# Encoder block with two attention branches and a routed mixture of experts

A Trainium2 kernel in raw Bass, and a series of changes to it. Each change is traced through the code, then its result is given.

The kernel normalises two 128-token tiles of `xin`, turns them into `hT`, and projects them with weight chunks that the sync queue streams through 12 SBUF slots. The tensor engine fills PSUM banks in alternation and signals `filled`; the scalar and vector engines empty them and signal `emptied`. Eight heads of two attention branches follow, then gating, the residual add into `xin`, and a router that ranks the tokens of each of 32 experts. Each expert gets one main visit of up to `CAP` columns, and experts with more tokens get further visits in a runtime loop over a list that the GpSimd engine builds. Explicit semaphores order every step between engines.

## The inputs

The reference program's inputs, by name, type and shape:

~~~text
x: float32 [1, 256, 1024]
positions: int32 [1, 256]
g_mix: float32 [1, 1024]
w_in: float32 [1, 1024, 4256]
g_cq: float32 [1, 384]
w_uq: float32 [1, 384, 768]
g_ckv: float32 [1, 256]
w_ukv: float32 [1, 256, 1024]
g_qnorm: float32 [1, 96]
g_knorm: float32 [1, 96]
w_o_sb: float32 [1, 512, 1024]
w_o_mla: float32 [1, 512, 1024]
w_out: float32 [1, 1024, 1024]
g_ffn: float32 [1, 1024]
w_router: float32 [1, 1024, 32]
b_router: float32 [1, 32]
w_up: float32 [1, 32, 1024, 2048]
b_up: float32 [1, 32, 2048]
w_down: float32 [1, 32, 1024, 1024]
b_down: float32 [1, 32, 1024]
~~~

## The kernel

This version passes the check below. Parts that the changes do not touch are left out, as marked.

~~~python
from contextlib import ExitStack
import math
import numpy as np
from concourse import mybir
from concourse.bass import ds
ALU = mybir.AluOpType
ACT = mybir.ActivationFunctionType
AX = mybir.AxisListType
F32 = mybir.dt.float32
F32R = mybir.dt.float32r
I32 = mybir.dt.int32
P = 128
D = 1024
KD = D // P
SEQ = 256
NT = SEQ // P
EPS = 1e-6
HEADS = 8
DH = 64
SBW = HEADS * DH
ROPE = 32
HALF = ROPE // 2
DQK = DH + ROPE
CQ, CKV = 384, 256
QT, KVT = CQ // P, CKV // P
THETA = 10000.0
CHUNK = 64
TOPK = 4
NE = 32
FF = 1024
LIMIT = 7.0
ALPHA = 1.702
NEG = -1.0e30
C_Q, C_K, C_V = 0, SBW, 2 * SBW
C_CQ = 3 * SBW
C_CKV = C_CQ + CQ
C_KR = C_CKV + CKV
C_GA = C_KR + ROPE
C_GB = C_GA + D
SLOTS = 12
SLOT = 2048
PER_EXPERT = 12
CAP = 64
COLS = 64
ROUNDS = SEQ // CAP
MAX_EXTRA = SEQ * TOPK // CAP
RING = 6
STAGE = 2
BIG_RANK = 3.0e38
TWO_PI_1 = 6.28125
TWO_PI_2 = float(np.float32(0.0019350051879882812))
TWO_PI_3 = float(2 * math.pi - TWO_PI_1 - TWO_PI_2)
ROUNDER = 12582912.0
def plan_chunks():
    return ([("lat", i) for i in range(3)] + [("uq", i) for i in range(2)] + [("ukv", 0)]
            + [("qkv", i) for i in range(6)] + [("gate", i) for i in range(8)] + [("bup", 0)]
            + [("osb", 0), ("omla", 0), ("osb", 1), ("omla", 1)]
            + [("wout", i) for i in range(4)] + [("router", 0), ("bdown", 0)])
def encoder_block(nc, x, positions, g_mix, w_in, g_cq, w_uq, g_ckv, w_ukv, g_qnorm, g_knorm, w_o_sb,
                  w_o_mla, w_out, g_ffn, w_router, b_router, w_up, b_up, w_down, b_down, out):
    chunks = plan_chunks()
    NCH = len(chunks)
    number = {c: n for n, c in enumerate(chunks)}
    ctx = ExitStack()
    att = ExitStack()
    def sb(name, shape, dt=F32, stack=ctx):
        return stack.enter_context(nc.sbuf_tensor(name, shape, dt))
    def sem(name):
        return ctx.enter_context(nc.semaphore(name))
# ... lines 70 to 86 left out
    with ctx:
        ps = ctx.enter_context(nc.psum_tensor("ps", [P, 8, 512], F32))
# ... lines 89 to 94 left out
        before = sb("before", [P, P])
        xin = sb("xin", [P, NT, D])
        hn = sb("hn", [P, NT, D])
        slot_no = sb("slot_no", [P, 2, COLS])
# ... lines 99 to 107 left out
        def sa(name, shape, dt=F32):
            return sb(name, shape, dt, att)
# ... lines 110 to 125 left out
        col_hi = sa("col_hi", [P, P])
        gains = sa("gains", [KD + QT + KVT, P])
        gT = sa("gT", [P, KD + QT + KVT])
        gq_bc = sa("gq_bc", [P, DQK])
        gk_bc = sa("gk_bc", [P, DQK])
# ... lines 131 to 147 left out
        o_mla_sb = hn[:, 0, :].rearrange("p (j s) -> p j s", j=4)
        k_mla = hn[:, :, 0:HEADS * DQK].rearrange("p t (h d) -> p t h d", h=HEADS)
        gates_flat = gates[:, :, :, :].rearrange("p k a s -> p (k a) s")
        cT, sqT = gates_flat[:, 0:5, :], gates_flat[:, 5:10, :]
        g_ffn_bc = kv[:, 0, :, :].rearrange("p h d -> p (h d)")
        h2T = hT
        att_bytes = nc.sbuf_bytes_remaining
        att.close()
        w_hi = sb("w_hi", [P, RING, SLOT], F32R)
        hTs = sb("hTs", [P, KD, 2, COLS], F32R)
        actT = sb("actT", [P, 8, 2, COLS], F32R)
        gu_sb = sb("gu_sb", [P, 2, 1024])
        y_sb = sb("y_sb", [P, D])
        pick = sb("pick", [P, NT, COLS])
        put = sb("put", [P, NT, 2, COLS])
        putT = sb("putT", [P, SEQ])
        u = sb("u", [P, 2, 4, COLS])
        gated = sb("gated", [P, 4, COLS])
        sig = sb("sig", [P, 4, COLS])
        act32 = sb("act32", [P, 4, COLS])
        gate_wT = sb("gate_wT", [NE, SEQ])
        more = sb("more", [1, 3, (ROUNDS - 1) * NE])
        codes = sb("codes", [1, 2, (ROUNDS - 1) * NE])
        found = sb("found", [1, (ROUNDS - 1) * NE])
        loaded = [sem(f"slot{s}_loaded") for s in range(SLOTS)]
        x_in = [sem(f"x_in{t}") for t in range(NT)]
        gains_in, small_in, gffn_in, out_done = sem("gains_in"), sem("small_in"), sem("gffn_in"), sem("out_done")
        consts = sem("consts")
        filled = sem("filled")
        emptied = [sem(f"bank{b}_emptied") for b in range(2)]
        dve_s, act_s = sem("dve_steps"), sem("act_steps")
        ssq_s, xhat_s, gt_ps, gt_s = sem("sumsq"), sem("xhat"), sem("gains_turned"), sem("gains_ready")
        lat_ss, lat_rs = sem("latent_sumsq"), sem("latent_rstd")
        red_s, cs_s = sem("angles_reduced"), sem("sincos")
        mla_q_s, mla_k_s = sem("mla_q_ready"), sem("mla_k_ready")
        turn_s = sem("qk_turned")
        turn_e = [sem(f"qk_bank{b}_emptied") for b in range(4)]
        z_s, bound_s, ln_s, sp_s, r_s, cap_s, a_s, av_s = (sem(n) for n in (
            "sb_scores", "sb_bounded", "sb_log", "sb_softplus", "sb_logweights", "sb_capped", "sb_weights", "sb_pv"))
        s_s, max_s, p_s, pn_s, pt_s, pte_s, mv_s = (sem(n) for n in (
            "mla_scores", "mla_max", "mla_exp", "mla_probs", "mla_probs_turned", "mla_probsT", "mla_pv"))
        oe_s = sem("heads_out")
        recip_s, root_s = sem("rms_recip"), sem("rms_root")
        mix_s, x1_s, h2_s = sem("mixed"), sem("x1_ready"), sem("h2_ready")
        top_s, expl_s, chosen_s, rank_s, count_s, wt_s = (sem(n) for n in (
            "logits_shifted", "logits_exp", "chosen_ready", "ranks_ready", "counts_ready", "gate_w_turned"))
        acc_s, pool_s, visits_s, out_s = sem("bias_summed"), sem("pool_steps"), sem("visits_ready"), sem("out_ready")
        gw_s, sum_in = sem("gate_w_ready"), sem("x1_squares")
        main = visit_semaphores("v", 0)
        extra = visit_semaphores("x", 1)
        again = [sem(f"chunk{c}_again") for c in range(PER_EXPERT)]
        w_upv = w_up.rearrange("l e (k p) n -> (l e) p k n", p=P)
        w_downv = w_down.rearrange("l e (k p) n -> (l e) p k n", p=P)
        xv = x.rearrange("b (t p) d -> p (b t) d", p=P)
        ov = out.rearrange("b (t p) d -> p (b t) d", p=P)
        posv = positions.rearrange("b (t p) -> p (b t)", p=P)
# ... lines 204 to 210 left out
        def chunk(c):
            name, i = c
            t = slot[number[c] % SLOTS]
            def view(k, n):
                return t[:, 0:k * n].rearrange("p (k n) -> p k n", k=k)
            if name == "lat":
                n = 256 if i < 2 else 160
                return view(KD, n), w_inv[:, :, C_CQ + 256 * i:C_CQ + 256 * i + n]
            if name == "uq":
                return view(QT, 384), w_uqv[:, :, 384 * i:384 * i + 384]
            if name == "ukv":
                return view(KVT, 1024), w_ukvv
            if name == "qkv":
                return view(KD, 256), w_inv[:, :, 256 * i:256 * i + 256]
            if name == "gate":
                c0 = (C_GA, C_GB)[i % 2] + 256 * (i // 2)
                return view(KD, 256), w_inv[:, :, c0:c0 + 256]
            if name == "osb":
                return view(4, 512), w_osv[:, :, 512 * i:512 * i + 512]
            if name == "omla":
                return view(4, 512), w_omv[:, :, 512 * i:512 * i + 512]
            if name == "wout":
                return view(KD, 256), w_outv[:, :, 256 * i:256 * i + 256]
            if name == "router":
                return view(KD, NE), w_rv
            if name == "bup":
                return t[0:NE, 0:2 * FF], b_up.rearrange("l e n -> (l e) n")
            return t[0:NE, 0:D], b_down.rearrange("l e n -> (l e) n")
        FILL_X = 0
        FILL_LAT = 4
        FILL_UP = 7
        FILL_QKV = 15
        FILL_GATE = 21
        FILL_BUP = 29
        FILL_MIX = 30
        FILL_OUT = 38
        FILL_H2 = 42
        FILL_LOGIT = 46
        FILL_RANK = 47
        FILL_WT = 48
        def last_fill(c):
            name, i = c
            return {"lat": FILL_LAT + i, "uq": FILL_UP + 2 * i + 1, "ukv": FILL_UP + 7, "qkv": FILL_QKV + i,
                    "gate": FILL_GATE + i, "bup": FILL_BUP, "osb": FILL_MIX + 4 * i + 3,
                    "omla": FILL_MIX + 4 * i + 3, "wout": FILL_OUT + i, "router": FILL_LOGIT,
                    }[name]
        def bank(n):
            return ps[:, n % 2, :]
        def up_piece(m):
            b = bank(FILL_UP + m)
            if m < 4:
                i, t = m // 2, m % 2
                return (q_mla[:, t, 4 * i:4 * i + 4, :], b[:, 0:384].rearrange("p (h d) -> p h d", h=4),
                        inv[:, 2 + t:3 + t])
            t, i = (m - 4) // 2, m % 2
            return (kv[:, t, 4 * i:4 * i + 4, :], b.rearrange("p (h d) -> p h d", h=4), inv[:, 4 + t:5 + t])
        PASSES = ("a", "b", "d")
        def expert_slot(kind, k, last=False):
            return (NCH + 4 * PASSES.index("a" if last else kind) + k) % SLOTS
        def load_chunk(sp, kind, k, e, s, signal):
            dst = slot[s][:, :].rearrange("p (k n) -> p k n", k=2)
            if kind == "d":
                src = w_downv[e, :, 2 * k:2 * k + 2, :]
            else:
                c0 = 1024 * (kind == "b")
                src = w_upv[e, :, 2 * k:2 * k + 2, c0:c0 + 1024]
            sp.dma_start(dst, src).then_inc(signal, 16)
        def split_hi(act, q, s, n, at, arrived, times):
            act.wait_ge(arrived, 16 * times)
            free(act, q.w_used, n - RING + 1, q.spare * RING)
            act.activation(w_hi[:, at, :], slot[s][:, :], ACT.Copy).then_inc(q.hi, 1)
        def split_lo(dve, q, s, n, at, arrived, times):
            dve.wait_ge(arrived, 16 * times)
            dve.wait_ge(q.hi, n + 1)
            dve.tensor_tensor(slot_lo[s][:, :], slot[s][:, :], w_hi[:, at, :].bitcast(F32),
                              ALU.subtract).then_inc(q.lo, 1)
        def free(eng, s, n, spare):
            if isinstance(n, int) and n + spare <= 0:
                return
            eng.wait_ge(s, n + spare)
# ... lines 291 to 333 left out
        def turn_put(pe, q, v, gathers):
            pe.wait_ge(q.put, v + 1)
            pe.wait_ge(q.ht_hi, gathers + q.spare)
            pe.wait_ge(q.ht_lo, gathers + q.spare)
            free(pe, q.putT, v, q.spare)
            for t in range(NT):
                mm = pe.transpose(ps[:, 2, P * t:P * t + P], put[:, t, :, :].rearrange("p a c -> p (a c)"), ident[:, :])
            mm.then_inc(q.put_turned, 1)
# ... lines 342 to 349 left out
        def copy_up(act, q, half, v, last):
            act.wait_ge(q.w_used, last + q.spare * RING)
            free(act, q.gu_turned, 2 * v + half - 1, 2 * q.spare)
            act.activation(gu_sb[:, half, :], ps[:, 0:2, :].rearrange("p b n -> p (b n)"), ACT.Copy).then_inc(q.p_read, 1)
        def copy_down(act, q, v, last):
            act.wait_ge(q.w_used, last + q.spare * RING)
            free(act, q.summed, v, q.spare)
            act.activation(y_sb[:, :], ps[:, 0:2, :].rearrange("p b n -> p (b n)"), ACT.Copy).then_inc(q.p_read, 1)
        def copy_put(act, q, v):
            act.wait_ge(q.put_turned, v + 1 + q.spare)
            free(act, q.summed, v, q.spare)
            act.activation(putT[:, :], ps[:, 2, 0:SEQ], ACT.Copy).then_inc(q.putT, 1)
        def tokens_hi(act, q, v):
            act.wait_ge(q.gathered, v + 1 + q.spare)
            act.activation(hTs[:, :, 0, :], ps[:, 2, :].rearrange("p (k c) -> p k c", k=KD), ACT.Copy
                           ).then_inc(q.ht_hi, 1)
        def sigmoid(act, q, m):
            act.wait_ge(q.glu, m + 1)
            act.activation(sig[:, :, :], u[:, 0, :, :], ACT.Sigmoid, scale=ALPHA).then_inc(q.sig, 1)
        def act_hi(act, q, half, m):
            act.wait_ge(q.act, m + 1)
            act.activation(actT[:, 4 * half:4 * half + 4, 0, :], act32[:, :, :], ACT.Copy).then_inc(q.act_hi, 1)
        def build_pick(dve, q, v, column):
            free(dve, q.gathered, v, q.spare)
            for t in range(NT):
                ins = dve.tensor_scalar(pick[:, t, :], slot_no[:, 0, :], rank_v[:, t, ds(column, 1)], None, ALU.is_equal)
            ins.then_inc(q.pick, 1)
        def build_put(dve, q, v, column, e):
            free(dve, q.put_turned, v, q.spare)
            for t in range(NT):
                ins = dve.tensor_scalar(put[:, t, :, :], slot_no[:, :, :], rank_v[:, t, ds(column, 1)],
                                        gate_w[:, t, ds(e, 1)], ALU.is_equal, ALU.mult)
            ins.then_inc(q.put, 1)
        def tokens_lo(dve, q, v):
            dve.wait_ge(q.ht_hi, v + 1 + q.spare)
            dve.tensor_tensor(hTs[:, :, 1, :], ps[:, 2, :].rearrange("p (k c) -> p k c", k=KD),
                              hTs[:, :, 0, :].bitcast(F32), ALU.subtract).then_inc(q.ht_lo, 1)
# ... lines 387 to 398 left out
        def times_sigmoid(dve, q, m):
            dve.wait_ge(q.sig, m + 1)
            dve.wait_ge(q.gated, m + 1)
            dve.tensor_tensor(act32[:, :, :], gated[:, :, :], sig[:, :, :], ALU.mult).then_inc(q.act, 1)
        def act_lo(dve, q, half, m):
            dve.wait_ge(q.act_hi, m + 1)
            dve.tensor_tensor(actT[:, 4 * half:4 * half + 4, 1, :], act32[:, :, :],
                              actT[:, 4 * half:4 * half + 4, 0, :].bitcast(F32), ALU.subtract).then_inc(q.act_lo, 1)
        rank_v = rank_in[:, :, :, :].rearrange("p t r e -> p t (r e)")
        PASS_AT = {"a": 0, "b": 4, "d": 8}
        def first_chunk(i, kind):
            if isinstance(i, int) and i == 0:
                return PASS_AT[kind]
            if isinstance(i, int) and i == NE:
                return 12 * NE - 4
            return 12 * i - 4 + PASS_AT[kind]
        def place(i, kind):
            return (PASS_AT[kind] - 4 * (not (isinstance(i, int) and i == 0))
                    - 8 * (isinstance(i, int) and i == NE)) % RING
        def pass_number(i, kind):
            if isinstance(i, int) and i == 0:
                return PASS_AT[kind] // 4
            if isinstance(i, int) and i == NE:
                return 3 * NE - 1
            return 3 * i - 1 + PASS_AT[kind] // 4
        def arrival(i, kind, k):
            last = isinstance(i, int) and i == NE
            s = expert_slot(kind, k, last)
            before_experts = len(range(s, NCH, SLOTS))
            return s, loaded[s], before_experts + (NE + 1 if last else i if kind == "d" else i + 1)
# ... lines 429 to 447 left out
            def hi(kind, k):
                s, arrived, times = arrival(i, kind, k)
                split_hi(act, q, s, first_chunk(i, kind) + k, (place(i, kind) + k) % RING, arrived, times)
# ... lines 451 to 485 left out
            def lo(kind, k):
                s, arrived, times = arrival(i, kind, k)
                split_lo(dve, q, s, first_chunk(i, kind) + k, (place(i, kind) + k) % RING, arrived, times)
# ... lines 489 to 524 left out
        def bodies(eng, body):
            body(eng, main, 0, True, False, False, True)
            body(eng, main, 1, True, True, False, True)
            with eng.Fori(2, NE - 1) as i:
                body(eng, main, i, True, True, True, True)
            body(eng, main, NE - 1, True, True, True, False)
            body(eng, main, NE, False, True, True, False)
        def further(eng, start, body):
            eng.wait_ge(visits_s, 1)
            n = eng.value_load(visit_i[0:1, 2, 0:1], min_val=0, max_val=MAX_EXTRA)
            with eng.If(n > 0):
                start()
                with eng.Fori(0, n) as j:
                    column = eng.value_load(visit_i[0:1, 0, ds(j, 1)], min_val=0, max_val=ROUNDS * NE - 1)
                    e = eng.value_load(visit_i[0:1, 1, ds(j, 1)], min_val=0, max_val=NE - 1)
                    body(j, column, e)
            return n
        block = ctx.enter_context(nc.Block())
        @block.sync
        def _(sp):
            def leave(sp, n):
                if n - SLOTS >= NCH - 1:
                    sp.wait_ge(acc_s, 1)
                elif n >= SLOTS:
                    sp.wait_ge(filled, last_fill(chunks[n - SLOTS]) + 1)
            for t in range(NT):
                sp.dma_start(xin[:, t, :], xv[:, t, :]).then_inc(x_in[t], 16)
            for n, c in enumerate(chunks):
                leave(sp, n)
                dst, src = chunk(c)
                sp.dma_start(dst, src).then_inc(loaded[n % SLOTS], 16)
            for kind in ("a", "b"):
                for k in range(4):
                    leave(sp, NCH + 4 * PASSES.index(kind) + k)
                    s, arrived, _ = arrival(0, kind, k)
                    load_chunk(sp, kind, k, 0, s, arrived)
            def body(i, kinds, before_kind=None):
                for kind in kinds:
                    e = i - 1 if kind == "d" else i
                    for k in range(4):
                        if isinstance(i, int) and i == 1 and kind == "d":
                            leave(sp, NCH + 8 + k)
                        else:
                            sp.wait_ge(main.w_used, first_chunk(i - 1, before_kind or kind) + k + 1)
                        s, arrived, _ = arrival(i, kind, k)
                        load_chunk(sp, kind, k, e, s, arrived)
            body(1, "dab")
            with sp.Fori(2, NE) as i:
                body(i, PASSES)
            body(NE, "d", "a")
            def start():
                sp.wait_ge(main.summed, NE)
            def load_again(j, column, e):
                sp.wait_ge(extra.summed, j + extra.spare)
                for kind in PASSES:
                    for k in range(4):
                        load_chunk(sp, kind, k, e, expert_slot(kind, k), again[4 * PASSES.index(kind) + k])
            further(sp, start, load_again)
            for t in range(NT):
                sp.wait_ge(out_s, 2 * (t + 1))
                sp.dma_start(ov[:, t, :], xin[:, t, :]).then_inc(out_done, 16)
            sp.wait_ge(out_done, 16 * NT)
        @block.gpsimd
        def _(pool):
            def const(ins):
                const.n += 1
                ins.then_inc(consts, 1)
                pool.wait_ge(consts, const.n)
# ... lines 593 to 618 left out
            const(pool.memset(slot_no[:, :, :], 1.0e6))
            const(pool.iota(slot_no[:, :, 0:CAP], pattern=[[0, 2], [1, CAP]], base=0, channel_multiplier=0,
                            allow_small_or_imprecise_dtypes=True))
            assert const.n == CONSTS, const.n
            steps = [0]
            def link(ins):
                steps[0] += 1
                ins.then_inc(pool_s, 1)
                pool.wait_ge(pool_s, steps[0])
            pool.wait_ge(count_s, 1)
            W = (ROUNDS - 1) * NE
            link(pool.iota(codes[:, 0, :], pattern=[[1, W]], base=NE, channel_multiplier=0,
                           allow_small_or_imprecise_dtypes=True))
            link(pool.iota(codes[:, 1, :], pattern=[[0, ROUNDS - 1], [1, NE]], base=0, channel_multiplier=0,
                           allow_small_or_imprecise_dtypes=True))
            for r in range(1, ROUNDS):
                c = NE * (r - 1)
                last = pool.tensor_scalar(more[:, 0, c:c + NE], count[0:1, :], float(CAP * r), None, ALU.is_gt)
            link(last)
            link(pool.tensor_copy(more[:, 1, :], more[:, 0, :]))
            a, b, shift = 1, 2, 1
            while shift < W:
                pool.tensor_copy(more[:, b, 0:shift], more[:, a, 0:shift])
                link(pool.tensor_tensor(more[:, b, shift:W], more[:, a, shift:W], more[:, a, 0:W - shift], ALU.add))
                a, b, shift = b, a, 2 * shift
            link(pool.tensor_copy(visit_f[:, 2, :], more[:, a, W - 1:W].to_broadcast([1, MAX_EXTRA])))
            link(pool.tensor_tensor(more[:, a, :], more[:, a, :], more[:, 0, :], ALU.mult))
            for v in range(MAX_EXTRA):
                for i in range(2):
                    link(pool.tensor_scalar(found[:, :], more[:, a, :], float(v + 1), None, ALU.is_equal))
                    link(pool.tensor_tensor(found[:, :], found[:, :], codes[:, i, :], ALU.mult))
                    link(pool.tensor_reduce(visit_f[:, i, v:v + 1], found[:, :], AX.XYZWC, ALU.add))
            pool.tensor_copy(visit_i[:, :, :], visit_f[:, :, :]).then_inc(visits_s, 1)
        @block.scalar
        def _(act):
            act.dma_start(gains[0:KD, :], g_mix.rearrange("l (k p) -> (l k) p", p=P)).then_inc(gains_in, 16)
            act.dma_start(gains[KD:KD + QT, :], g_cq.rearrange("l (k p) -> (l k) p", p=P)).then_inc(gains_in, 16)
            act.dma_start(gains[KD + QT:, :], g_ckv.rearrange("l (k p) -> (l k) p", p=P)).then_inc(gains_in, 16)
            act.dma_start(pos_i[:, :], posv, allow_slow_non_contiguous=True).then_inc(small_in, 16)
            act.dma_start(gq_bc[:, :], g_qnorm[0, :].partition_broadcast(P)).then_inc(small_in, 16)
            act.dma_start(gk_bc[:, :], g_knorm[0, :].partition_broadcast(P)).then_inc(small_in, 16)
            act.dma_start(br_bc[:, :], b_router[0, :].partition_broadcast(P)).then_inc(small_in, 16)
            steps = [0]
            def link(ins):
                steps[0] += 1
                ins.then_inc(act_s, 1)
                act.wait_ge(act_s, steps[0])
            def root(i):
                a, b = RMS[i]
                act.wait_ge(recip_s, i + 1)
                act.activation(inv[:, a:b], inv[:, a:b], ACT.Sqrt).then_inc(root_s, 1)
            act.preload_act_table(ACT.Sqrt)
            for t in range(NT):
                act.wait_ge(x_in[t], 16)
                act.activation(hn[:, t, :], xin[:, t, :], ACT.Square, accum_out=st[:, t:t + 1]).then_inc(ssq_s, 1)
            root(0)
            act.wait_ge(gt_ps, 1)
            act.activation(gT[:, :], ps[:, 7, 0:KD + QT + KVT], ACT.Copy).then_inc(gt_s, 1)
            act.wait_ge(gt_s, 1)
            for n in (0, 2):
                act.wait_ge(filled, FILL_X + n + 1)
                for i in range(2):
                    k = 2 * n + i
                    last = act.activation(hT[:, k, :], bank(n)[:, SEQ * i:SEQ * i + SEQ], ACT.Copy,
                                          scale=gT[:, k:k + 1])
                last.then_inc(emptied[n % 2], 1)
            for n in range(3):
                b = bank(FILL_LAT + n)
                act.wait_ge(filled, FILL_LAT + n + 1)
                w = 2 if n < 2 else 1
                act.activation(sqT[:, 2 * n:2 * n + w, :], b[:, 0:w * SEQ].rearrange("p (j s) -> p j s", j=w),
                               ACT.Square)
                if n == 2:
                    act.activation(kr[:, :, :], b[:, SEQ:SEQ + NT * ROPE].rearrange("p (t d) -> p t d", t=NT),
                                   ACT.Copy)
                for i in range(w):
                    j = 2 * n + i
                    last = act.activation(cT[:, j, :], b[:, SEQ * i:SEQ * i + SEQ], ACT.Copy,
                                          scale=gT[:, KD + j:KD + j + 1])
# ... lines 698 to 701 left out
            act.wait_ge(lat_rs, 1)
            for m in range(8):
                n = FILL_UP + m
                if n % 2:
                    continue
                act.wait_ge(filled, n + 1)
                dst, src, scale = up_piece(m)
                act.activation(dst, src, ACT.Copy, scale=scale).then_inc(emptied[0], 1)
            for m in range(6):
                if m in (1, 3):
                    root(m // 2 + 2)
                n = FILL_QKV + m
                act.wait_ge(filled, n + 1)
                src = bank(n).rearrange("p (j s) -> p j s", j=2)
                if m < 2:
                    ins = act.activation(qT[:, 2 * m:2 * m + 2, :], src, ACT.Copy, scale=DH ** -0.5)
                elif m < 4:
                    ins = act.activation(kT[:, 2 * m - 4:2 * m - 2, :], src, ACT.Copy)
                else:
                    ins = act.activation(v_sb[:, :, 256 * (m - 4):256 * (m - 4) + 256], src, ACT.Copy)
                ins.then_inc(emptied[n % 2], 1)
            for h in range(0, HEADS, 2):
                act.wait_ge(turn_s, h + 1)
                act.activation(qkT[0:DQK, h, :, :], ps[0:DQK, TURN[h % 4], :].rearrange("p (a s) -> p a s", a=2),
                               ACT.Copy).then_inc(turn_e[h % 4], 1)
            act.preload_act_table_set("natural_log_exp_and_others")
            for h in range(HEADS):
                e = stick[:, h % 2, :]
                act.wait_ge(bound_s, h + 1)
                link(act.activation(e, e, ACT.Exp))
                act.activation(e, e, ACT.Ln, bias=1.0).then_inc(ln_s, 1)
                act.wait_ge(max_s, h + 1)
                act.activation(prob[:, h % 2, 0:P], ps[:, 5, 0:P], ACT.Exp, scale=DQK ** -0.5,
                               bias=st[:, 36:37], accum_out=st[:, 40:41])
                act.activation(prob[:, h % 2, P:384], ps[:, 5, P:384], ACT.Exp, scale=DQK ** -0.5,
                               bias=st[:, 37:38], accum_out=st[:, 41:42]).then_inc(p_s, 1)
                act.wait_ge(cap_s, h + 1)
                act.activation(stay[:, h % 2, :], stay[:, h % 2, :], ACT.Exp).then_inc(a_s, 1)
                act.wait_ge(pt_s, h + 1)
                if h >= 2:
                    act.wait_ge(mv_s, h - 1)
                act.activation(probT[:, h % 2, :], ps[:, 6, 0:384], ACT.Copy).then_inc(pte_s, 1)
                n = FILL_GATE + h
                act.wait_ge(filled, n + 1)
                act.activation(gates[:, h - h % 2:h - h % 2 + 2, h % 2, :], bank(n).rearrange("p (j s) -> p j s", j=2),
                               ACT.Copy).then_inc(emptied[n % 2], 1)
                if h % 2:
                    j = h // 2
                    act.wait_ge(av_s, h + 1)
                    act.wait_ge(mv_s, h + 1)
                    c = SEQ * (j % 2)
                    act.activation(o_sb[:, j, :], ps[:, 4, c:c + SEQ], ACT.Copy)
                    act.activation(o_mla_sb[:, j, :], ps[:, 7, c:c + SEQ], ACT.Copy).then_inc(oe_s, 1)
            act.wait_ge(emptied[0], FILL_BUP // 2 + 1)
            act.wait_ge(emptied[1], FILL_BUP // 2)
            act.activation(gates[:, :, :, :], gates[:, :, :, :], ACT.Sigmoid).then_inc(mix_s, 1)
            n = FILL_BUP
            act.wait_ge(filled, n + 1)
            act.activation(b_upT[:, :, :, :, :], bank(n).rearrange("p (a b j e) -> p a b j e", a=2, b=2, j=4),
                           ACT.Copy).then_inc(emptied[n % 2], 1)
            act.dma_start(g_ffn_bc, g_ffn[0, :].partition_broadcast(P)).then_inc(gffn_in, 16)
            act.preload_act_table(ACT.Sqrt)
            for i in range(4):
                act.wait_ge(x1_s, i + 1)
                for t in range(NT):
                    c = 120 + 4 * t + i
                    last = act.activation(hn[:, t, 256 * i:256 * i + 256], xin[:, t, 256 * i:256 * i + 256],
                                          ACT.Square, accum_out=st[:, c:c + 1])
                last.then_inc(sum_in, 1)
            root(4)
            for n in (FILL_H2, FILL_H2 + 2):
                act.wait_ge(filled, n + 1)
                k = 2 * (n - FILL_H2)
                act.activation(h2T[:, k:k + 2, :], bank(n).rearrange("p (j s) -> p j s", j=2), ACT.Copy
                               ).then_inc(emptied[0], 1)
            act.wait_ge(top_s, 1)
            act.activation(expl[:, :, :], expl[:, :, :], ACT.Exp).then_inc(expl_s, 1)
            tokens_hi(act, main, 0)
            act.wait_ge(filled, FILL_WT + 1)
            act.activation(gate_wT[:, :], ps[0:NE, 0, 0:SEQ], ACT.Copy).then_inc(wt_s, 1)
            bodies(act, act_body)
            copy_down(act, main, NE - 1, first_chunk(NE, "d") + 4)
            copy_put(act, main, NE - 1)
            def start():
                act.sem_inc(extra.p_read, 1)
                act.sem_inc(extra.ht_hi, 1)
                act.sem_inc(extra.putT, 1)
            def visit(j, column, e):
                def hi(kind):
                    for k in range(4):
                        c = 4 * PASSES.index(kind) + k
                        split_hi(act, extra, expert_slot(kind, k), 12 * j + c, c % RING, again[c], j + 1)
# ... lines 794 to 804 left out
                copy_put(act, extra, j)
            further(act, start, visit)
        @block.vector
        def _(dve):
            steps = [0]
            def link(ins):
                steps[0] += 1
                ins.then_inc(dve_s, 1)
                dve.wait_ge(dve_s, steps[0])
            def rstd(i, parts, ready=None):
                a, b = RMS[i]
                v, y, t = var[:, a:b], inv[:, a:b], half_vy[:, a:b]
                for src, width, c0, c1 in parts:
                    last = dve.tensor_scalar(var[:, c0:c1], src, 1.0 / width, EPS, ALU.mult, ALU.add)
                link(last)
                dve.reciprocal(y, v).then_inc(recip_s, 1)
                dve.wait_ge(root_s, i + 1)
                link(dve.scalar_tensor_tensor(out=t, in0=v, scalar=-0.5, in1=y, op0=ALU.mult, op1=ALU.mult))
                link(dve.tensor_tensor(t, t, y, ALU.mult))
                ins = dve.scalar_tensor_tensor(out=y, in0=t, scalar=1.5, in1=y, op0=ALU.add, op1=ALU.mult)
                if ready is None:
                    link(ins)
                else:
                    ins.then_inc(ready, 1)
            dve.wait_ge(ssq_s, NT)
            for t in range(NT):
                dve.wait_ge(x_in[t], 16)
            rstd(0, ((st[:, 0:2], D, 0, 2),))
            for t in range(NT):
                dve.tensor_scalar(hn[:, t, :], xin[:, t, :], inv[:, t:t + 1], None, ALU.mult).then_inc(xhat_s, 1)
            dve.wait_ge(small_in, 16 * 4)
            dve.wait_ge(consts, CONSTS)
            link(dve.tensor_copy(pos_f[:, :], pos_i[:, :]))
            for t in range(NT):
                last = dve.tensor_scalar(ang[:, t, :], inv_freq[:, :], pos_f[:, t:t + 1], None, ALU.mult)
            link(last)
            dve.tensor_scalar(turns[:, 0, :, :], ang[:, :, :], 1.0 / (2 * math.pi), None, ALU.mult)
            link(dve.tensor_scalar(turns[:, 1, :, :], ang[:, :, :], 1.0 / (2 * math.pi), 0.25, ALU.mult, ALU.add))
            link(dve.tensor_scalar(turns[:, :, :, :], turns[:, :, :, :], ROUNDER, ROUNDER, ALU.add, ALU.subtract))
            for a in range(2):
                last = dve.scalar_tensor_tensor(out=red[:, a, :, :], in0=turns[:, a, :, :], scalar=-TWO_PI_1,
                                                in1=ang[:, :, :], op0=ALU.mult, op1=ALU.add)
            link(last)
            for part in (TWO_PI_2, TWO_PI_3):
                link(dve.scalar_tensor_tensor(out=red[:, :, :, :], in0=turns[:, :, :, :], scalar=-part,
                                              in1=red[:, :, :, :], op0=ALU.mult, op1=ALU.add))
            link(dve.tensor_scalar(red[:, 1, :, :], red[:, 1, :, :], math.pi / 2, None, ALU.add))
            lim = 3.1415925
            dve.tensor_scalar(red[:, :, :, :], red[:, :, :, :], lim, -lim, ALU.min, ALU.max).then_inc(red_s, 1)
            dve.wait_ge(gt_s, 1)
            for n in (1, 3):
                dve.wait_ge(filled, FILL_X + n + 1)
                for i in range(2):
                    k = 2 * n + i
                    last = dve.tensor_scalar(hT[:, k, :], bank(n)[:, SEQ * i:SEQ * i + SEQ], gT[:, k:k + 1], None,
                                             ALU.mult)
# ... lines 861 to 884 left out
                def trig(a, t):
                    c = cs[:, a, t, :]
                    return c.unsqueeze(1).to_broadcast([P, heads, HALF]) if heads else c
# ... lines 888 to 967 left out
            for i in range(4):
                n = FILL_OUT + i
                dve.wait_ge(filled, n + 1)
                xs = xin[:, :, 256 * i:256 * i + 256]
                dve.tensor_tensor(xs, xs, bank(n).rearrange("p (t s) -> p t s", t=NT), ALU.add).then_inc(
                    emptied[n % 2], 1)
# ... lines 974 to 979 left out
            rstd(4, ((st[:, 128:130], D, 38, 40),))
            dve.wait_ge(gffn_in, 16)
            for t in range(NT):
                dve.scalar_tensor_tensor(out=hn[:, t, :], in0=xin[:, t, :], scalar=inv[:, 38 + t:39 + t], in1=g_ffn_bc,
                                         op0=ALU.mult, op1=ALU.mult).then_inc(h2_s, 1)
            for n in (FILL_H2 + 1, FILL_H2 + 3):
# ... lines 986 to 1010 left out
            for r in range(1, ROUNDS):
                dve.tensor_scalar(rank_in[:, :, r, :], rank_in[:, :, 0, :], -1.0 - CAP * r, None, ALU.add)
            link(dve.tensor_scalar(rank_in[:, :, 0, :], rank_in[:, :, 0, :], -1.0, None, ALU.add))
            build_pick(dve, main, 0, 0)
# ... lines 1015 to 1025 left out
            def start():
                dve.sem_inc(extra.ht_lo, 1)
                dve.sem_inc(extra.u, 1)
            def visit(j, column, e):
                def lo(kind):
                    for k in range(4):
                        c = 4 * PASSES.index(kind) + k
                        split_lo(dve, extra, expert_slot(kind, k), 12 * j + c, c % RING, again[c], j + 1)
# ... lines 1034 to 1036 left out
                lo("b")
                for half in range(2):
                    m = 2 * j + half
                    gate_up(dve, extra, half, m, e)
                    times_sigmoid(dve, extra, m)
                    act_lo(dve, extra, half, m)
                build_put(dve, extra, j, column, e)
                lo("d")
                dve.wait_ge(extra.summed, j + 1 + extra.spare)
            further(dve, start, visit)
            dve.wait_ge(main.summed, NE)
            for t in range(NT):
                for b in range(2):
                    xs = xin[:, t, 512 * b:512 * b + 512]
                    dve.tensor_tensor(xs, xs, ps[:, 4 + 2 * t + b, :], ALU.add).then_inc(out_s, 1)
        @block.tensor
        def _(pe):
            def fill(n):
                if n >= 2:
                    pe.wait_ge(emptied[n % 2], n // 2)
            def weights(c):
                n = number[c]
                pe.wait_ge(loaded[n % SLOTS], 16 * (n // SLOTS + 1))
                return chunk(c)[0]
            pe.wait_ge(consts, 3)
            pe.wait_ge(gains_in, 16 * 3)
            pe.transpose(ps[:, 7, 0:KD + QT + KVT], gains[:, :], ident[0:KD + QT + KVT, 0:KD + QT + KVT]
                         ).then_inc(gt_ps, 1)
            pe.wait_ge(xhat_s, NT)
            for n in range(4):
                fill(n)
                for i in range(2):
                    for t in range(NT):
                        k = 2 * n + i
                        mm = pe.transpose(bank(n)[:, SEQ * i + P * t:SEQ * i + P * t + P], hn[:, t, P * k:P * k + P],
                                          ident[:, :])
                mm.then_inc(filled, 1)
            for b in range(2):
                pe.wait_ge(emptied[b], 2)
            def turned(n, i, w, c0):
                for k in range(KD):
                    mm = pe.matmul(bank(n)[:, SEQ * i:SEQ * i + SEQ], w[:, k, c0:c0 + P], hT[:, k, :],
                                   start=k == 0, stop=k == KD - 1)
                return mm
            for i in range(3):
                n = FILL_LAT + i
                fill(n)
                w = weights(("lat", i))
                mm = turned(n, 0, w, 0)
                if i < 2:
                    mm = turned(n, 1, w, P)
# ... lines 1088 to 1094 left out
            pe.wait_ge(emptied[1], 3)
            for c, (j0, j1) in enumerate(((0, QT), (QT, QT + KVT))):
                for t in range(NT):
                    for j in range(j0, j1):
# ... lines 1099 to 1101 left out
            for i in range(2):
                w = weights(("uq", i))
                for t in range(NT):
                    n = FILL_UP + 2 * i + t
                    fill(n)
                    for k in range(QT):
                        mm = pe.matmul(bank(n)[:, 0:384], cT[:, k, P * t:P * t + P], w[:, k, :],
                                       start=k == 0, stop=k == QT - 1)
                    mm.then_inc(filled, 1)
            w = weights(("ukv", 0))
            for t in range(NT):
                for i in range(2):
                    n = FILL_UP + 4 + 2 * t + i
                    fill(n)
                    for k in range(KVT):
                        mm = pe.matmul(bank(n), cT[:, QT + k, P * t:P * t + P], w[:, k, 512 * i:512 * i + 512],
                                       start=k == 0, stop=k == KVT - 1)
                    mm.then_inc(filled, 1)
# ... lines 1120 to 1263 left out
            def start():
                pe.sem_inc(extra.w_used, RING)
                pe.sem_inc(extra.gathered, 1)
                pe.sem_inc(extra.gu_turned, 2)
                pe.sem_inc(extra.put_turned, 1)
                pe.sem_inc(extra.summed, 1)
# ... lines 1270 to 1279 left out
TURN = (2, 3, 5, 6)
CONSTS = 34
RMS = ((0, 2), (2, 6), (6, 22), (22, 38), (38, 40))
_INS = ['x', 'positions', 'g_mix', 'w_in', 'g_cq', 'w_uq', 'g_ckv', 'w_ukv', 'g_qnorm', 'g_knorm', 'w_o_sb',
        'w_o_mla', 'w_out', 'g_ffn', 'w_router', 'b_router', 'w_up', 'b_up', 'w_down', 'b_down']
def kernel(**inputs):
# ... lines 1286 to 1291 left out
    for name in _INS:
        a = _np.ascontiguousarray(inputs[name])
        arrays[f"in_{name}_dram"] = a
        args.append(nc.dram_tensor(f"in_{name}_dram", a.shape, _mybir.dt.from_np(a.dtype), kind="ExternalInput").ap())
    args.append(nc.dram_tensor("out_0_dram", inputs["x"].shape, F32, kind="ExternalOutput").ap())
# ... lines 1297 to 1300 left out
~~~

## The check

Each version is built for the chip and then run in the instruction-level simulator with its race detector on. The run must end, and the outputs must be finite and agree with the reference within bounds. A version can fail by a data race (a PSUM bank conflict among them), a semaphore race, a deadlock, NaN or inf, wrong values, a read of memory that it has not written, or a refusal by the build. The simulator fills memory that was never written with NaN and refuses most reads of bytes that still belong to an earlier tile.

## Change 1, to the kernel above

~~~diff
--- before.py
+++ after.py
@@ -827,8 +827,6 @@
                 else:
                     ins.then_inc(ready, 1)
             dve.wait_ge(ssq_s, NT)
-            for t in range(NT):
-                dve.wait_ge(x_in[t], 16)
             rstd(0, ((st[:, 0:2], D, 0, 2),))
             for t in range(NT):
                 dve.tensor_scalar(hn[:, t, :], xin[:, t, :], inv[:, t:t + 1], None, ALU.mult).then_inc(xhat_s, 1)
~~~

The change removes the vector engine's two direct waits on x_in, leaving its wait for ssq_s to reach NT ahead of the first rstd. Two things are to be checked: whether ssq_s at NT implies that both loads of xin have landed before dve reads it, and whether dve's later in-place adds into xin are also ordered after those loads.

The sync queue loads `xin[:, t, :]` with `.then_inc(x_in[t], 16)`, one semaphore per tile. The scalar engine runs `act.wait_ge(x_in[t], 16)` before the Square that reads that tile, and each Square carries `.then_inc(ssq_s, 1)`. Two Squares make the two increments, so `dve.wait_ge(ssq_s, NT)` passes only when both have completed, and each completed Square stands behind the full 16 of its own load. Both tiles have landed when `rstd(0, ...)` starts and when dve reads `xin` to write `hn`. The same wait puts dve's write of `hn[:, t, :]` after the Squares' writes there.

The in-place adds `dve.tensor_tensor(xs, xs, bank(n)...` run in the `FILL_OUT` loop, later in the same vector program. The vector sequencer cannot issue them before it has passed the wait for `ssq_s`. The chain from load through `x_in[t]`, Square and `ssq_s` to dve therefore covers them too, as it covers the closing adds into `xin`.

Verdict: it passes the check.

Result: the version passed the check.

## Change 2, to the kernel above

~~~diff
--- before.py
+++ after.py
@@ -760,7 +760,6 @@
             act.activation(b_upT[:, :, :, :, :], bank(n).rearrange("p (a b j e) -> p a b j e", a=2, b=2, j=4),
                            ACT.Copy).then_inc(emptied[n % 2], 1)
             act.dma_start(g_ffn_bc, g_ffn[0, :].partition_broadcast(P)).then_inc(gffn_in, 16)
-            act.preload_act_table(ACT.Sqrt)
             for i in range(4):
                 act.wait_ge(x1_s, i + 1)
                 for t in range(NT):
~~~

The change removes the scalar engine's preload of the Sqrt table between the load of g_ffn_bc and the Square activations on xin. Two things are to be checked: whether the Square activations that write hn and st remain ordered by x1_s and sum_in, and whether a table set holding Sqrt is active when root(4) runs.

Each trip of `for i in range(4)` starts with `act.wait_ge(x1_s, i + 1)`, and the two Squares after it write `hn[:, t, 256 * i:256 * i + 256]` and `st[:, c:c + 1]` with c = 120 + 4 * t + i. The eight columns 120 to 127 are distinct. The second Square of each trip carries `last.then_inc(sum_in, 1)`, four increments in all. The removed `act.preload_act_table(ACT.Sqrt)` has no operand in SBUF or PSUM, no wait and no `then_inc`, so the waits, writes and counts on both sides of it are the same.

`root(4)` waits for `recip_s` at 5 and runs `ACT.Sqrt` on `inv[:, 38:40]`. The last function other than Copy before this block was `ACT.Sigmoid` on `gates`, so another set can be active when the Squares begin. The Trainium skill, "ScalarE: Activation LUTs", states that a compiler pass puts a load before every activation that needs one. Sqrt therefore reads its own table, and the load may fall elsewhere on the queue.

Verdict: it passes the check.

Result: the version passed the check.

## Change 3, to the kernel above

~~~diff
--- before.py
+++ after.py
@@ -651,9 +651,9 @@
             pool.tensor_copy(visit_i[:, :, :], visit_f[:, :, :]).then_inc(visits_s, 1)
         @block.scalar
         def _(act):
-            act.dma_start(gains[0:KD, :], g_mix.rearrange("l (k p) -> (l k) p", p=P)).then_inc(gains_in, 16)
-            act.dma_start(gains[KD:KD + QT, :], g_cq.rearrange("l (k p) -> (l k) p", p=P)).then_inc(gains_in, 16)
-            act.dma_start(gains[KD + QT:, :], g_ckv.rearrange("l (k p) -> (l k) p", p=P)).then_inc(gains_in, 16)
+            act.dma_start(gains[0:KD, :], g_mix.rearrange("l (k p) -> (l k) p", p=P)).then_inc(small_in, 16)
+            act.dma_start(gains[KD:KD + QT, :], g_cq.rearrange("l (k p) -> (l k) p", p=P)).then_inc(small_in, 16)
+            act.dma_start(gains[KD + QT:, :], g_ckv.rearrange("l (k p) -> (l k) p", p=P)).then_inc(small_in, 16)
             act.dma_start(pos_i[:, :], posv, allow_slow_non_contiguous=True).then_inc(small_in, 16)
             act.dma_start(gq_bc[:, :], g_qnorm[0, :].partition_broadcast(P)).then_inc(small_in, 16)
             act.dma_start(gk_bc[:, :], g_knorm[0, :].partition_broadcast(P)).then_inc(small_in, 16)
~~~

The change makes the three loads into gains signal small_in instead of gains_in, with every wait left as it was. Two things are to be checked: whether dve's wait for small_in at 16 * 4 guarantees that pos_i and the other small inputs have landed, and whether pe's wait for gains_in at 16 * 3 can be met before the transpose of gains.

Seven loads on the scalar queue now raise `small_in`: three into `gains`, then `pos_i`, `gq_bc`, `gk_bc` and `br_bc`, 7 * 16 = 112 in all. None waits for another, and dve waits for `16 * 4` = 64. The Trainium skill, "DMA: Bandwidth & Descriptors", says that completion is not FIFO per issuing engine and that loads in flight on one semaphore can fill each other's count. The 64 can come from the first four loads or from the last four. If `gains` and `gq_bc` supply it, `link(dve.tensor_copy(pos_f[:, :], pos_i[:, :]))` can read `pos_i` before it lands. The wait names no definite set of loads, which is a semaphore race and a real hazard on the chip.

`pe.wait_ge(gains_in, 16 * 3)` is a second fault: no load raises `gains_in`, so the transpose of `gains` would never issue. That shows only once every engine has stopped. Dve reaches its wait needing `x_in` from the sync queue's loads, and `ssq_s` and `root_s`, which act supplies before its own wait for `gt_ps`, so the race is met first.

Verdict: it fails with a semaphore race.

Result: the version failed with a semaphore race.

~~~text
SemaphoreRace: DVE (I-1368) waits for semaphore $115 small_in >= 64, which can be met by Activation (I-686) (incremented it to 16), Activation (I-687) (incremented it to 32), Activation (I-688) (incremented it to 48), Activation (I-689) (incremented it to 64) and also by Activation (I-689) (incremented it to 64), Activation (I-690) (incremented it to 80), Activation (I-691) (incremented it to 96), Activation (I-692) (incremented it to 112): on hardware the wait may pass after either.
~~~
